# A change to a kernel

A Trainium2 kernel in Tile for eight cores. Each change is traced through the code before it is run; then its result is given, and at the end why.

## The inputs

From the reference program:

~~~python
D_MODEL = 1024
BATCH = 1
SEQ = 256
DEPTH = 2
N_A_LAYERS = DEPTH // 2
N_B_LAYERS = DEPTH - N_A_LAYERS
ALPHA = (2.0 * DEPTH) ** 0.25
BETA = (8.0 * DEPTH) ** -0.25
LN_EPS = 1e-5
ROPE_THETA = 10000.0
NEG = -1e30
RET_HEADS = 4
RET_DK = D_MODEL // RET_HEADS
RET_DV = 2 * RET_DK
RET_CHUNK = 128
NSA_HEADS = 16
NSA_GROUPS = 4
NSA_REP = NSA_HEADS // NSA_GROUPS
NSA_DH = D_MODEL // NSA_HEADS
KV_W = NSA_GROUPS * NSA_DH
CMP_LEN = 32
CMP_STRIDE = 16
CMP_HIDDEN = 256
SLC_BLOCK = 64
SLC_TOPK = 16
WINDOW = 512
Q_BLOCK = 128
FORCE_BONUS = 1e3
N_EXPERTS = 16
N_EXPERT_GROUPS = 4
EXPERTS_PER_GROUP = N_EXPERTS // N_EXPERT_GROUPS
TOP_K = 2
D_EXPERT = 512
kernel_name = 'hybrid_retnet_nsa_moe'
~~~

The reference program's inputs, by name, type and shape, before any split over the cores:

~~~text
x: bfloat16 [1, 256, 1024]
ret_w_in: bfloat16 [1, 1024, 6144]
ret_w_out: bfloat16 [1, 2048, 1024]
nsa_w_kv: bfloat16 [1024, 1536]
cmp_pe_k: bfloat16 [32, 64]
cmp_pe_v: bfloat16 [32, 64]
cmp_k_w1: bfloat16 [2048, 256]
cmp_k_w2: bfloat16 [256, 64]
cmp_v_w1: bfloat16 [2048, 256]
cmp_v_w2: bfloat16 [256, 64]
nsa_w_in: bfloat16 [1, 1024, 1072]
nsa_w_out: bfloat16 [1, 1024, 1024]
router_w: bfloat16 [1024, 16]
router_b: bfloat16 [16]
moe_w_gate: bfloat16 [2, 16, 1024, 512]
moe_w_up: bfloat16 [2, 16, 1024, 512]
moe_w_down: bfloat16 [2, 16, 512, 1024]
ln_mix_g: bfloat16 [2, 1024]
ln_mix_b: bfloat16 [2, 1024]
ln_ffn_g: bfloat16 [2, 1024]
ln_ffn_b: bfloat16 [2, 1024]
~~~

## The kernel

This version passes the check below. Parts that the changes do not touch are left out, as marked.

~~~python
import math
import numpy as np
import concourse.bass as bass
from concourse import mybir
BF = mybir.dt.bfloat16
F32 = mybir.dt.float32
ALU = mybir.AluOpType
ACTF = mybir.ActivationFunctionType
AX = mybir.AxisListType
GROUPS = [list(range(8))]
ALPHA = 4.0 ** 0.25
EPS = 1e-5
S8 = ("core_a", "core_b", "hbm")
def input_shard_spec():
    return {
        "moe_w_gate": (None, S8, None, None),
        "moe_w_up": (None, S8, None, None),
        "moe_w_down": (None, S8, None, None),
        "ret_w_out": (None, S8, None),
    }
def _tables():
    t = np.arange(256)
# ... lines 23 to 37 left out
    ident = np.eye(128)
# ... lines 39 to 46 left out
    for tt in range(2):
# ... lines 48 to 57 left out
    masks = np.concatenate([np.zeros((128, 128)), cm, cmpm.reshape(128, 32), np.zeros((128, 128)), cm.T, cmpT, tri, iota, ind, blk], 1)
    return rope, dec, mats, masks, vm
def kernel(tc, ins, outs):
# ... lines 61 to 63 left out
    def const(name, a, dt):
        return nc.inline_tensor(np.ascontiguousarray(a.astype(dt)), name=name)
# ... lines 66 to 73 left out
    with tc.sbuf_pool(name="sb", bufs=1) as sb, tc.sbuf_pool(name="wk", bufs=2) as wk, \
            tc.psum_pool(name="ps", bufs=8) as pp:
        def bank(dt=F32):
            return pp.tile([128, 512 if dt == F32 else 1024], dt, name="bank", tag="bank")
        ret_cm = tc.sbuf_pool(name="ret", bufs=1)
        rp = ret_cm.__enter__()
        mats = sb.tile([128, 256], BF, name="mats")
        xb = rp.tile([128, 2, 1024], BF, name="xb")
        xo = rp.tile([128, 256], BF, name="xo")
        rope = sb.tile([128, 4, 256], BF, name="rope")
        dec = rp.tile([128, 384], BF, name="dec")
        masks = sb.tile([128, 1184], BF, name="masks")
        vm = sb.tile([128, 2], F32, name="vm")
        wq = rp.tile([128, 8, 256], BF, name="wq")
        wkk = rp.tile([128, 8, 256], BF, name="wkk")
        wv = rp.tile([128, 8, 512], BF, name="wv")
        wg = rp.tile([128, 8, 256], BF, name="wg")
        wo = rp.tile([128, 2, 1024], BF, name="wo")
        lnraw = sb.tile([64, 128], BF, name="lnraw")
        lnrow = sb.tile([32, 256], BF, name="lnrow")
        rwb = sb.tile([128, 8, 16], BF, name="rwb")
        rbb = sb.tile([1, 16], BF, name="rbb")
        mg, mu_, md = {}, {}, {}
        def kp(ap):
            return ap.rearrange("(k p) c -> p k c", p=128)
# ... lines 99 to 116 left out
        for i, nm in enumerate(["ln_mix_g", "ln_mix_b", "ln_ffn_g", "ln_ffn_b"]):
# ... lines 118 to 123 left out
        def dep(i_, after):
            tc.add_manual_dep(i_.ins, after.ins.name, mybir.DependencyInfo(mybir.DependencyClass.Sync, mybir.DependencyReason.DATA))
        def after_(i_, prev):
            tc.add_manual_dep(i_.ins, prev.ins.name, mybir.DependencyInfo(mybir.DependencyClass.NoSync, mybir.DependencyReason.SCHED_ONLY))
        def gated(after, **kw):
            d = sy(**kw)
            if after is not None:
                tc.add_manual_dep(d.ins, after.ins.name, mybir.DependencyInfo(mybir.DependencyClass.Sync, mybir.DependencyReason.DATA))
        MW = {"g": (mg, "moe_w_gate", [128, 8, 512]), "u": (mu_, "moe_w_up", [128, 8, 512])}
        def load_moe(l, kinds, after, parts=2, only=(0, 1)):
            for kd in kinds:
                d, nm, shp = MW[kd[0]]
                e = int(kd[1])
                if 0 in only:
                    d.setdefault(l, {})[e] = sb.tile(shp, BF, name=f"{nm}{e}", tag=f"{nm}{e}")
                t = d[l][e]
                n = shp[1] // parts
                for q in only:
                    gated(after, out=t[:, q * n:q * n + n], in_=kp(ins[nm][l, e])[:, q * n:q * n + n])
        def load_down(l, after):
            md[l] = [sb.tile([128, 4, 1024], BF, name=f"moe_w_down{e}", tag=f"moe_w_down{e}") for e in range(2)]
            for q in range(2):
                for e in range(2):
                    gated(after, out=md[l][e][:, :, q * 512:q * 512 + 512], in_=kp(ins["moe_w_down"][l, e])[:, :, q * 512:q * 512 + 512])
        load_moe(0, ["g0", "u0"], None)
        ident = mats[:, 0:128]
        perm = mats[:, 128:256]
        pe_last = [None]
        def mm(*a, **kw):
            pe_last[0] = nc.tensor.matmul(*a, **kw)
            return pe_last[0]
        def transpose(*a):
            pe_last[0] = nc.tensor.transpose(*a)
            return pe_last[0]
        V, A, G = nc.vector, nc.scalar, nc.gpsimd
        ones2 = sb.tile([128, 256], BF, name="ones2")
        V.memset(ones2[:], 1.0)
        ones = sb.tile([128, 128], BF, name="ones")
        o512 = sb.tile([128, 1], BF, name="o512")
        V.memset(ones[:], 1.0)
        V.memset(o512[:], 1.0 / 512)
        a2a1_s = sb.tile([128, 2, 1024], BF, name="a2a1_s", tag="xs")
        a2a1_d = [sb.tile([128, 1024], BF, name=f"a2a1_d{i}") for i in range(2)]
        hg = [sb.tile([128, 2, 1024] if i != 1 else [128, 8, 8, 32], BF, name=f"hg{i}") for i in range(3)]
        hs = [sb.tile([128, 256], BF, name=f"hs{i}") for i in range(3)]
        hsd = sb.tile([128, 8, 32], BF, name="hsd")
        wsrc = [sb.tile([32, 8, 3], F32, name=f"wsrc{i}") for i in range(2)]
        wdst = [sb.tile([128, 2, 3], F32, name=f"wdst{i}") for i in range(2)]
        moe_s = {}
        moe_d = [[sb.tile([128, 1024], BF, name=f"moe_d{i}{j}") for j in range(2)] for i in range(2)]
        os_ = sb.tile([128, 8, 32], BF, name="os_")
        od = sb.tile([128, 8, 32], BF, name="od")
        fin_s = sb.tile([128, 256], BF, name="fin_s")
        fin_d = sb.tile([128, 8, 256], BF, name="fin_d")
        shared = [*a2a1_d, *hg, *wdst, *moe_d[0], *moe_d[1], od, fin_d]
        gb = sb.tile([128, 64], F32, name="gb")
        rwg = sb.tile([128, 2, 8, 16], F32, name="rwg")
        GB = sb.tile([128, 2, 2, 2, 256], BF, name="GB")
        ident32 = sb.tile([128, 128], F32, name="ident32")
        blk32 = sb.tile([128, 128], F32, name="blk32")
        ones32 = sb.tile([1, 128], F32, name="ones32")
        eps2 = sb.tile([1, 3], F32, name="eps2")
# ... lines 186 to 188 left out
        nhalf = sb.tile([128, 2], F32, name="nhalf")
        G.memset(nhalf[:], -0.5)
        rb32 = sb.tile([32, 16], F32, name="rb32")
        def lnp(kind, l):
            return (gb[:, kind * 32 + l * 8:kind * 32 + l * 8 + 8], gb[:, kind * 32 + 16 + l * 8:kind * 32 + 24 + l * 8])
        def bc_t(col):
            return col.unsqueeze(2).to_broadcast([128, 8, 32])
        def bc_b(row):
            return row.unsqueeze(1).to_broadcast([128, 8, 32])
        def warm(src, n):
            p = bank()
            prev = pe_last[0]
            for i in range(n):
                i_ = mm(p[:, 0:256], ones2[:, 0:128], src, start=True, stop=True)
                if i == 0 and prev is not None:
                    after_(i_, prev)
        def layer_norm(z_ps, resid, kind, l, out, out32=None, route=None, fill=0):
            z = wk.tile([128, 256], F32, name="z")
            st = wk.tile([128, 3], F32, name="st")
# ... lines 208 to 211 left out
            sq = wk.tile([128, 256], BF, name="sq")
# ... lines 213 to 220 left out
            mv = wk.tile([128, 3], F32, name="mv")
            var = wk.tile([128, 1], F32, name="var")
            V.tensor_copy(mv[:], ps[:, 0:3])
            vi = V.scalar_tensor_tensor(var[:], mv[:, 0:1], mv[:, 2:3], mv[:, 1:2], ALU.mult, ALU.add)
            rs = wk.tile([128, 1], F32, name="rs")
            G.tensor_tensor(rs[:], var[:], nhalf[:, 0:1], ALU.pow)
            t = wk.tile([128, 256], F32, name="t")
            ti = V.scalar_tensor_tensor(t[:], z[:], mv[:, 0:1], GB[:, kind, l, 0], ALU.subtract, ALU.mult)
            after_(ti, vi)
            if route is not None:
                zt = wk.tile([128, 2, 4, 32], F32, name="zt")
# ... lines 232 to 245 left out
        with tc.collective(replica_groups=GROUPS, shared_outs=[t[:] for t in shared], sems=len(shared) + 1) as cc:
            sem = dict(zip([id(t) for t in shared], cc.sems))
            fsem = cc.sems[-2:]
            def send(dst, src, pattern, kind, sizes):
                kw = {kind: pattern}
                n = cc.remote_dma_broadcast_einops(dst, src, remote_sem=sem[id(dst_t[0])], sizes=sizes, **kw)
                cc.wait_inc(sem[id(dst_t[0])], n, acquire=[dst])
            dst_t = [None]
            def xchg(dst_tile, dst, src, pattern, kind, **sizes):
                dst_t[0] = dst_tile
                send(dst, src, pattern, kind, sizes or None)
            xT = rp.tile([128, 8, 256], BF, name="xT")
            warm(ones2[:], 11)
            for a in range(2):
                for half in range(2):
                    pt = bank(BF)
                    for b in range(4):
                        transpose(pt[:, b * 128:b * 128 + 128], xb[:, a, (half * 4 + b) * 128:(half * 4 + b + 1) * 128], ident)
                    (V.tensor_copy if half == 0 else A.copy)(xT[:, half * 4:half * 4 + 4, a * 128:a * 128 + 128],
                                                             pt[:, 0:512].rearrange("p (b t) -> p b t", b=4))
            def bc2(ap):
                return ap.unsqueeze(1).to_broadcast([128, 2, 256])
            qk, pin = [], [None]
            for w, nm in ((wq, "q"), (wkk, "k")):
                p = bank()
                for b in range(2):
                    for k in range(8):
                        i_ = mm(p[:, b * 256:b * 256 + 256], w[:, k, b * 128:b * 128 + 128], xT[:, k, :], start=k == 0, stop=k == 7)
                        if pin[0] is not None:
                            after_(i_, pin[0])
                        pin[0] = None
                pin[0] = i_
                c = rp.tile([128, 2, 256], BF, name="c" + nm)
                s = rp.tile([128, 2, 256], BF, name="s" + nm)
# ... lines 280 to 282 left out
                r = rp.tile([128, 2, 256], BF, name=f"r{nm}")
# ... lines 284 to 287 left out
            vt = rp.tile([128, 2, 512], BF, name="vt")
            vs = rp.tile([128, 2], F32, name="vs")
            vmb = rp.tile([128, 2, 128], BF, name="vmb")
            pv = [bank(), bank()]
            def vproj(hf, a):
                for k in range(8):
                    i_ = mm(pv[a][:, hf * 256:hf * 256 + 256], xT[:, k, a * 128:a * 128 + 128], wv[:, k, hf * 256:hf * 256 + 256], start=k == 0, stop=k == 7)
                return i_
            vproj(0, 0)
            vproj(0, 1)
# ... lines 298 to 302 left out
            at = rp.tile([128, 384], BF, name="at")
# ... lines 304 to 308 left out
            th = rp.tile([128, 512], F32, name="th")
            A.activation(th[:], pg[:], ACTF.Tanh, scale=0.5)
            sg = rp.tile([128, 2, 256], BF, name="sg")
            V.scalar_tensor_tensor(sg[:].rearrange("p b t -> p (b t)"), th[:], 1.0, pg[:], ALU.add, ALU.mult)
            for a in range(2):
                gpin = vproj(1, a)
                A.activation(vt[:, a, :], pv[a][:], ACTF.Copy, accum_out=vs[:, a:a + 1])
                V.tensor_scalar(vmb[:, a, :], ones[:], vs[:, a:a + 1], -1.0 / 512, ALU.mult, ALU.mult)
            pt = bank(BF)
            after_(transpose(pt[:, 0:64], lnraw[:], ident[0:64, 0:64]), gpin)
            A.copy(gb[:], pt[:, 0:64])
            gbb = sb.tile([128, 64], BF, name="gbb")
            A.copy(gbb[:], pt[:, 0:64])
            pb = bank()
            mm(pb[0:32, 0:16], ones[0:1, 0:32], rbb[:], start=True, stop=True)
            V.tensor_scalar(rb32[:], pb[0:32, 0:16], 2.0, 1.0, ALU.mult, ALU.add)
            osq = rp.tile([128, 4, 256], BF, name="osq")
            pre = rp.tile([128, 2, 256], BF, name="pre")
            def tperm(ap):
                return ap.rearrange("p (a s b) -> p s a b", a=2, s=8)
            def tnat(ap):
                return ap.rearrange("p (s a b) -> p s a b", a=2, s=8)
            pob = [bank() for _ in range(4)]
            for b in range(4):
                o = pob[b][:, 0:256]
                mm(o, vt[:, 0, b * 128:b * 128 + 128], at[:, 0:256], start=True, stop=False)
                mm(o, vmb[:, 0, :], at[:, 0:256], start=False, stop=False)
            for b in (2, 3, 0, 1):
                o = pob[b][:, 128:256]
                mm(o, vt[:, 1, b * 128:b * 128 + 128], at[:, 256:384], start=False, stop=False)
                mm(o, vmb[:, 1, :], at[:, 256:384], start=False, stop=True)
            pq_ = None
            for b in (2, 3, 0, 1):
                o = tnat(pob[b][:, 0:256])
                i_ = A.activation(tperm(osq[:, b, :]), o, ACTF.Square)
                if pq_ is not None:
                    after_(i_, pq_)
                pq_ = i_
                if b < 2:
                    V.tensor_tensor(tperm(pre[:, b, :]), o, tnat(sg[:, b, :]), ALU.mult)
            sel = sb.tile([32, 32, 32], BF, name="sel_ln")
            G.tensor_copy(sel[:], ident[0:32, 0:32].unsqueeze(2).to_broadcast([32, 32, 32]))
            pbw = bank()
            for l in range(2):
                for q in range(2):
                    c = (l * 2 + q) * 16
                    for b in range(8):
                        mm(pbw[0:32, c:c + 16], gbb[:, q * 16 + l * 8 + b:q * 16 + l * 8 + b + 1].to_broadcast([128, 32]), rwb[:, b, :], start=b == 0, stop=b == 7)
                G.tensor_tensor(rwg[:, l], rwb[:], lnp(0, l)[0].unsqueeze(2).to_broadcast([128, 8, 16]), ALU.mult)
            bw = sb.tile([32, 2, 16], F32, name="bw")
            ngw = sb.tile([32, 2, 16], F32, name="ngw")
# ... lines 360 to 372 left out
            vr = rp.tile([128, 2], F32, name="vr")
            V.tensor_scalar(vr[:], pst[:, 0:2], 4.0, 4.0 * EPS, ALU.mult, ALU.add)
            rsr = rp.tile([128, 2], F32, name="rsr")
# ... lines 376 to 383 left out
            def ln_rows(kind, l):
                p = bank()
                for q in range(2):
                    for c in range(4):
                        mm(p[32 * c:32 * c + 32, q * 256:q * 256 + 256], sel[:, 8 * (2 * kind + q) + 4 * l + c, :], lnrow[:], start=True, stop=True)
                return A.copy(GB[:, kind, l].rearrange("p q f -> p (q f)"), p[:])
            lr = ln_rows(0, 0)
            after_(lr, last2)
            warm(ones2[:], 8)
            def a2a(tiles_d, tile_s):
                for j in range(2):
                    xchg(tiles_d[j], tiles_d[j][:], tile_s[:, j, :], "R (S b) f -> S (R b) f", "rearrange", b=16)
            def reduce8(tiles_d):
                p = bank()
                for j in range(2):
                    for c in range(4):
                        mm(p[32 * c:32 * c + 32, 0:256], ind[:, 32 * j:32 * j + 32], tiles_d[j][:, c * 256:c * 256 + 256],
                                      start=j == 0, stop=j == 1)
                return p[:, 0:256]
            def gather(i):
                xchg(hg[i], hg[i][:].rearrange("p r b t -> p r (b t)"), hsd[:].rearrange("p b t -> p (b t)"),
                     "R p f -> S p R f", "repeat")
            def gather_tok(i):
                n = 0
                for c in range(4):
                    n += cc.remote_dma_broadcast_einops(
                        hg[i][:, :, c * 256:c * 256 + 256], hs[i][32 * c:32 * c + 32, :], remote_sem=sem[id(hg[i])],
                        repeat="R (a b) f -> S (R b) a f", sizes=dict(a=2))
                cc.wait_inc(sem[id(hg[i])], n, acquire=[hg[i][:]])
            def router0(i, pl, mv, rs):
                x1 = wk.tile([32, 16], F32, name="x1")
                V.scalar_tensor_tensor(x1[:], ngw[:, i, :], mv[0:32, 0:1], pl[0:32, 0:16], ALU.mult, ALU.add)
                lg = wk.tile([32, 16], F32, name="lg")
                lgi = V.scalar_tensor_tensor(lg[:], x1[:], rs[0:32, :], bw[:, i, :], ALU.mult, ALU.add)
                th = wk.tile([32, 16], F32, name="aff")
                A.activation(th[:], lg[:], ACTF.Tanh, scale=0.5)
                return th, lgi
            def router(i, th):
                sl = wk.tile([32, 4, 2, 4], F32, name="sel")
                th4, rb4 = (t[:].rearrange("p (g e) -> p g e", g=4).unsqueeze(2).to_broadcast([32, 4, 2, 4]) for t in (th, rb32))
                V.tensor_tensor(sl[:], th4, rb4, ALU.add)
                s1 = sl[:, :, 0, :]
                pr = wk.tile([32, 4, 2, 4], F32, name="pr")
# ... lines 427 to 429 left out
                cp = wk.tile([32, 16, 4], F32, name="cp")
                cp4 = cp[:].rearrange("p (g e) j -> p g e j", g=4)
                V.tensor_tensor(cp4, s1.unsqueeze(2).to_broadcast([32, 4, 4, 4]), s1.unsqueeze(3).to_broadcast([32, 4, 4, 4]), ALU.is_gt)
                gs = wk.tile([32, 4], F32, name="gs")
                V.tensor_reduce(gs[:], pr[:].rearrange("p g k e -> p g (k e)"), AX.X, ALU.max)
                cn = wk.tile([32, 16], F32, name="cn")
                V.tensor_reduce(cn[:], cp[:], AX.X, ALU.add)
                gm = wk.tile([32, 1], F32, name="gm")
                V.tensor_reduce(gm[:], gs[:], AX.X, ALU.max)
                V.tensor_scalar(cn[:], cn[:], 1.5, None, ALU.is_lt)
                V.scalar_tensor_tensor(cn[:], th[:], 1.0, cn[:], ALU.add, ALU.mult)
                ge = wk.tile([32, 4, 2], F32, name="ge")
                V.tensor_scalar(ge[:], gs[:].unsqueeze(2).to_broadcast([32, 4, 2]), gm[:], None, ALU.is_ge)
                sm = wk.tile([32, 1], F32, name="sm")
                m = V.scalar_tensor_tensor(wsrc[i][:, :, 0:2], cn[:].rearrange("p (s e) -> p s e", e=2), 1.0,
                                           ge[:].rearrange("p g s -> p (g s)").unsqueeze(2).to_broadcast([32, 8, 2]), ALU.mult, ALU.mult, accum_out=sm[:])
                m = V.tensor_copy(wsrc[i][:, :, 2], sm[:].to_broadcast([32, 8]))
                xchg(wdst[i], wdst[i][:], wsrc[i][:].rearrange("p s e -> p (s e)"), "R (a b) (S e) -> S (R b) a e", "rearrange", a=2, e=3)
                return m
            iota1 = masks[:, 928:992]
            tri = masks[:, 800:928]
            ind = masks[:, 992:1056]
            G.tensor_copy(ident32[:], ident)
            G.tensor_copy(blk32[:], masks[:, 1056:1184])
            def moe(l, h):
                m4 = wk.tile([128, 4], BF, name="m4")
                V.tensor_scalar(m4[:].rearrange("p (a e) -> p a e", a=2), wdst[l][:, :, 0:2], 0.0, None, ALU.is_gt)
                pp4 = bank()
                mm(pp4[:, 0:4], tri, m4[:], start=True, stop=False)
                mm(pp4[:, 2:4], ones[:], m4[:, 0:2], start=False, stop=True)
                pcn = bank()
                mm(pcn[:, 0:2], ones[:], m4[:, 0:2], start=True, stop=False)
                mm(pcn[:, 0:2], ones[:], m4[:, 2:4], start=False, stop=True)
                warm(ones2[:], 4)
                pm = sb.tile([128, 4], BF, name=f"pm{l}")
                V.scalar_tensor_tensor(pm[:], pp4[:, 0:4], 1.0, m4[:], ALU.add, ALU.mult)
                w4 = wk.tile([128, 4], BF, name="w4")
                rc = wk.tile([128, 2], F32, name="rc")
                cnt = sb.tile([128, 1], mybir.dt.int32, name=f"cnt{l}")
                moe_s[l] = sb.tile([128, 2, 1024], BF, name=f"moe_s{l}", tag="xs")
                marks = []
                def over_round():
                    P = wk.tile([128, 2, 2, 64], BF, name="Pm")
                    PW = wk.tile([128, 2, 128], BF, name="PW")
                    pf = wk.tile([128, 4], F32, name="opf", bufs=1)
# ... lines 475 to 479 left out
                    G.tensor_tensor(PW[:].rearrange("p a (e j) -> p (a e) j", e=2), P4,
                                    w4[:].unsqueeze(2).to_broadcast([128, 4, 64]), ALU.mult)
                    xg = wk.tile([128, 8, 128], BF, name="xg")
                    for qr in range(4):
# ... lines 484 to 490 left out
                    act = wk.tile([128, 2, 4, 64], BF, name="act")
                    for e in range(2):
                        for hp in range(2):
# ... lines 494 to 501 left out
                            gu = wk.tile([128, 256], F32, name="ogu", bufs=1)
                            th = wk.tile([128, 128], F32, name="thm")
                            A.copy(gu[:], p[:, 0:256])
                            A.activation(th[:], p[:, 0:128], ACTF.Tanh, scale=0.5)
                            G.tensor_scalar(th[:], th[:], 1.0, None, ALU.add)
                            G.tensor_tensor(th[:], th[:], gu[:, 0:128], ALU.mult)
# ... lines 508 to 510 left out
                    for a in range(2):
                        transpose(pwt[:, a * 128:a * 128 + 128], PW[:, a, :], ident)
                    PWT = wk.tile([128, 2, 128], BF, name="PWT")
                    A.copy(PWT[:].rearrange("p a b -> p (a b)"), pwt[:, 0:256])
                    he = wk.tile([128, 1024], BF, name="he")
# ... lines 516 to 522 left out
                    for a in range(2):
                        for hf in range(2):
                            p = bank()
                            mm(p[:], PWT[:, a, :], he[:, hf * 512:hf * 512 + 512], start=True, stop=True)
                            ot = wk.tile([128, 512], BF, name="oot", bufs=1)
                            A.copy(ot[:], p[:])
                            dst = moe_s[l][:, a, hf * 512:hf * 512 + 512]
                            G.tensor_tensor(dst, ot[:], dst, ALU.add)
                def round_():
                    P = wk.tile([128, 2, 2, 64], BF, name="Pm")
                    PW = wk.tile([128, 2, 128], BF, name="PW")
                    P4 = P[:].rearrange("p a e j -> p (a e) j")
                    mk = V.tensor_tensor(P4, iota1.unsqueeze(1).to_broadcast([128, 4, 64]),
                                    pm[:].unsqueeze(2).to_broadcast([128, 4, 64]), ALU.is_equal)
                    V.tensor_reduce(cnt[:], pcn[:, 0:2], AX.X, ALU.max)
                    xg = wk.tile([128, 8, 128], BF, name="xg")
                    for qr in range(4):
                        p = bank()
                        for b in range(2):
                            d = (qr * 2 + b) * 128
                            for a in range(2):
                                mm(p[:, b * 128:b * 128 + 128], h[:, a, d:d + 128], P[:, a].rearrange("p e j -> p (e j)"),
                                   start=a == 0, stop=a == 1)
                        (A.copy if qr % 2 == 0 else V.tensor_copy)(xg[:, qr * 2:qr * 2 + 2, :].rearrange("p b j -> p (b j)"), p[:, 0:256])
                    V.reciprocal(rc[:], wdst[l][:, :, 2])
                    V.tensor_tensor(w4[:].rearrange("p (a e) -> p a e", a=2), wdst[l][:, :, 0:2], rc[:].unsqueeze(2).to_broadcast([128, 2, 2]), ALU.mult)
                    V.tensor_tensor(PW[:].rearrange("p a (e j) -> p (a e) j", e=2), P4,
                                    w4[:].unsqueeze(2).to_broadcast([128, 4, 64]), ALU.mult)
                    act = wk.tile([128, 2, 4, 64], BF, name="act")
                    for e in range(2):
                        for hp in range(2):
# ... lines 554 to 561 left out
                            th = wk.tile([128, 128], F32, name="thm")
                            A.activation(th[:], p[:, 0:128], ACTF.Tanh, scale=0.5)
                            V.scalar_tensor_tensor(th[:], th[:], 1.0, p[:, 0:128], ALU.add, ALU.mult)
                            V.scalar_tensor_tensor(act[:, e, hp * 2:hp * 2 + 2, :].rearrange("p a j -> p (a j)"), p[:, 128:256], 0.5, th[:], ALU.mult, ALU.mult)
# ... lines 566 to 568 left out
                    for a in range(2):
                        transpose(pwt[:, a * 128:a * 128 + 128], PW[:, a, :], ident)
                    PWT = wk.tile([128, 2, 128], BF, name="PWT")
                    V.tensor_copy(PWT[:].rearrange("p a b -> p (a b)"), pwt[:, 0:256])
# ... lines 573 to 578 left out
                    he = wk.tile([128, 1024], BF, name="he")
                    for qr in range(4):
                        (A.copy if qr % 2 == 0 else V.tensor_copy)(he[:, qr * 256:qr * 256 + 256], ph[qr // 2][:, qr % 2 * 256:qr % 2 * 256 + 256])
                    for a in range(2):
                        for hf in range(2):
                            p = bank()
                            mm(p[:], PWT[:, a, :], he[:, hf * 512:hf * 512 + 512], start=True, stop=True)
                            mk2 = (V.tensor_copy if a > hf else A.copy)(moe_s[l][:, a, hf * 512:hf * 512 + 512], p[:])
                    marks.extend([mk, mk2])
                    return nmax
                nmax = round_()
                with tc.If(nmax > 64, preferred_fallthrough_block=True):
                    for _ in range(3):
                        over_round()
                a2a(moe_d[l], moe_s[l])
                return marks
            x32 = sb.tile([128, 256], F32, name="x32")
            G.tensor_copy(x32[:], xo[:])
# ... lines 597 to 599 left out
            nq = np_.tile([128, 8, 128], BF, name="nq")
            nk = np_.tile([128, 8, 128], BF, name="nk")
            nc_ = np_.tile([128, 8, 128], BF, name="nc_")
            nvg = np_.tile([128, 8, 134], BF, name="nvg")
            w1k = np_.tile([128, 16, 256], BF, name="w1k")
            w1v = np_.tile([128, 16, 256], BF, name="w1v")
            w2k = np_.tile([128, 2, 64], BF, name="w2k")
            w2v = np_.tile([128, 2, 64], BF, name="w2v")
            peraw = np_.tile([32, 128], BF, name="peraw")
            nwo = np_.tile([128, 8, 1024], BF, name="nwo")
            wkv, win = ins["nsa_w_kv"], ins["nsa_w_in"]
            def nsa_loads(m):
                gated(m, out=rope[:, 2:4], in_=c_rope3[:, 2:4])
                gated(m, out=masks[:, 0:800], in_=c_masks[:, 0:800])
                for off, part in ((0, 0), (64, 1)):
                    gated(m, out=nc_[:, :, off:off + 64], in_=kp(wkv[:, bass.ds(head * 64 + part * 256, 64)]))
                gated(m, out=nq[:], in_=kp(win[0, :, bass.ds(pid * 128, 128)]))
                for off, part in ((0, 2), (64, 4)):
                    gated(m, out=nk[:, :, off:off + 64], in_=kp(wkv[:, bass.ds(head * 64 + part * 256, 64)]))
                gated(m, out=peraw[0:16, :], in_=ins["cmp_pe_k"][:, :].rearrange("(k a) d -> k (a d)", a=2))
                gated(m, out=peraw[16:32, :], in_=ins["cmp_pe_v"][:, :].rearrange("(k a) d -> k (a d)", a=2))
            def load_w1(m, t, nm):
                for q in range(2):
                    gated(m, out=t[:, q * 8:q * 8 + 8], in_=kp(ins[nm][:, :])[:, q * 8:q * 8 + 8])
            def nsa_loads2(m):
                load_w1(m, w1k, "cmp_k_w1")
                for off, part in ((0, 3), (64, 5)):
                    gated(m, out=nvg[:, :, off:off + 64], in_=kp(wkv[:, bass.ds(head * 64 + part * 256, 64)]))
                gated(m, out=nvg[:, :, 128:134], in_=kp(win[0, :, bass.ds(pid * 6 + 1024, 6)]))
            a2a(a2a1_d, a2a1_s)
            h32 = [sb.tile([128, 256], F32, name=f"h32_{i}") for i in range(3)]
            load_moe(0, ["g1"], prep)
            load_moe(0, ["u1"], prep, only=(0,))
            def ln_route(i, z, resid):
                out = []
                def go(th):
                    gather_tok(2 * i)
                    out.append(router(i, th))
                layer_norm(z, resid, 0, i, hs[2 * i], h32[2 * i], route=(lambda pl, mv, rs: router0(i, pl, mv, rs), go))
                return out[0]
            m = ln_route(0, reduce8(a2a1_d), x32)
            for kl in ((1, 0), (0, 1), (1, 1)):
# ... lines 642 to 650 left out
            for j in range(2):
                transpose(pt[:, j * 128:j * 128 + 128], hs[1][:, j * 128:j * 128 + 128], ident)
            m = V.tensor_copy(hsd[:].rearrange("p (c j) t -> p j c t", j=2), pt[:, 0:256].rearrange("p (j c t) -> p j c t", j=2, c=4))
            gather(1)
# ... lines 655 to 661 left out
            H = hg[1]
            pt = bank(BF)
            dep(transpose(pt[:, 0:32], peraw[:], ident[0:32, 0:32]), m)
            kcd = np_.tile([128, 2, 8, 18], BF, name="kcd")
            pe4 = pt[:, 0:32].rearrange("p (i o j) -> p i o j", i=2, o=2)
# ... lines 667 to 669 left out
            def proj(p, c0, w, m=128):
                for k in range(8):
                    mm(p[0:m, c0:c0 + 256].rearrange("p (r t) -> p r t", r=8), w[:, k, :], H[:, :, k, :], start=k == 0, stop=k == 7)
# ... lines 673 to 675 left out
            hr = np_.tile([128, 8, 256], BF, name="hr")
            for tt in range(2):
                (A.copy if tt else G.tensor_copy)(hr[:, :, tt * 128:tt * 128 + 128].rearrange("p b (r t) -> p b r t", r=4),
                                                  H[:, tt * 4:tt * 4 + 4].rearrange("p r b t -> p b r t"))
            proj(bc_, 0, nc_)
            xc = np_.tile([64, 256], BF, name="xc")
            A.copy(xc[:], pcv[0:64])
            def even(ap, o):
                return ap.rearrange("p (n j o) -> p j n o", j=8, o=2)[:, :, :, o]
            vz = np_.tile([128, 2, 2, 65], BF, name="vz")
            V.memset(vz[:, :, :, 64:65], 1.0)
            vcm = np_.tile([16, 65], BF, name="vcm")
            V.memset(vcm[:], 0.0)
            V.memset(vcm[:, 64:65], 1.0)
            kcm = np_.tile([64, 16], BF, name="kcm")
            V.memset(kcm[:], 0.0)
            V.tensor_copy(kcd[64:128, 1, :, 1:17], even(pcv[64:128], 1))
            proj(bq_, 0, nq)
            mm(pcr[0:64], perm[0:64, 0:64], xc[:], start=True, stop=True)
            A.copy(kcd[0:64, 1, :, 1:17], even(pcv[64:128], 0))
            xq = np_.tile([128, 256], BF, name="xq")
            A.copy(xq[:], pq)
            tcv = np_.tile([64, 2, 256], BF, name="tcv")
# ... lines 699 to 702 left out
            proj(bk_, 0, nk)
            mm(pqr, perm, xq[:], start=True, stop=True)
            xk = np_.tile([128, 256], BF, name="xk")
            A.mul(xk[:], pk, 0.125)
            tq = np_.tile([128, 2, 256], BF, name="tq")
            G.tensor_tensor(tq[:, 0], xq[:], cosn, ALU.mult)
            V.tensor_tensor(tq[:, 1], pqr, sinn, ALU.mult)
            qd = np_.tile([128, 2, 256], BF, name="qd")
            tk = np_.tile([128, 2, 256], BF, name="tk")
            G.tensor_tensor(tk[:, 0], xk[:], cosn, ALU.mult)
            kz = np_.tile([128, 256], BF, name="kz")
            gt = np_.tile([128, 2, 6], F32, name="gt")
            def vals(tt):
                p = bank()
                for k in range(8):
                    mm(p[:, 0:134], hr[:, k, tt * 128:tt * 128 + 128], nvg[:, k, :], start=k == 0, stop=k == 7)
                A.copy(vz[:, tt, :, 0:64], p[:, 0:128].rearrange("p (b d) -> p b d", b=2))
                A.activation(gt[:, tt, :], p[:, 128:134], ACTF.Tanh, scale=0.5)
                G.tensor_scalar(gt[:, tt, :], gt[:, tt, :], 0.5, 0.5, ALU.mult, ALU.add)
                G.tensor_scalar(gt[:, tt, 0:6:3], gt[:, tt, 0:6:3], vm[:, tt:tt + 1], None, ALU.mult)
            vals(0)
            mm(pkr, perm, xk[:], start=True, stop=True)
            ps, sT, nm, PT = {}, {}, {}, {}
            def score_mask(tt):
                n = 128 * (tt + 1)
                for br in range(2):
                    p = bank()
                    ps[tt, br] = p[:].rearrange("p (h k) -> p h k", h=2)[:, :, 0:n]
                    mm(ps[tt, br], ident, masks[:, 256 - n:256].unsqueeze(1).to_broadcast([128, 2, n]), start=True, stop=False)
            def score(tt):
                n = 128 * (tt + 1)
                for h in range(2):
                    for br in range(2):
                        r = slice(br * 64, br * 64 + 64)
                        mm(ps[tt, br][:, h, :], qd[r, h, tt * 128:tt * 128 + 128], kz[r, 0:n], start=False, stop=h == 1)
            def rowmax(tt, br):
                nm[tt, br] = np_.tile([128, 2], BF, name=f"nm{tt}{br}")
                return V.tensor_reduce(nm[tt, br][:], ps[tt, br], AX.X, ALU.max, negate=True)
            def score_t(tt):
                nk_ = tt + 1
                mk_ = masks[:, 544 - 128 * nk_:544].rearrange("p (k q) -> p k q", k=nk_).unsqueeze(2).to_broadcast([128, nk_, 2, 128])
                for br in range(2):
                    sT[tt, br] = bank()[:, 0:256 * nk_].rearrange("p (k h q) -> p k h q", k=nk_, h=2)
                    mm(sT[tt, br], ident, mk_, start=True, stop=False)
                for kt in range(nk_):
                    for br in range(2):
                        r = slice(br * 64, br * 64 + 64)
                        mm(sT[tt, br][:, kt], kz[r, kt * 128:kt * 128 + 128], qd[r, :, tt * 128:tt * 128 + 128], start=False, stop=False)
            def expo(tt, br):
                nk_ = tt + 1
                for h in range(2):
                    mm(sT[tt, br][:, :, h, :], nm[tt, br][:, h:h + 1].to_broadcast([128, 128]),
                       ident.unsqueeze(1).to_broadcast([128, nk_, 128]), start=False, stop=h == 1)
                PT[tt, br] = np_.tile([128, nk_, 2, 128], BF, name=f"PT{tt}{br}")
                A.activation(PT[tt, br][:], sT[tt, br], ACTF.Exp)
            score_mask(1)
            ph = bank()
            def hidden(i, w1):
                for hb in range(2):
                    c = (i * 2 + hb) * 32
                    for k in range(16):
                        o = k // 8
                        mm(ph[:, c + 16 * o:c + 16 * o + 16], w1[:, k, hb * 128:hb * 128 + 128], kcd[:, i, k % 8, 2 * o:2 * o + 16], start=k % 8 == 0, stop=k % 8 == 7)
            hidden(0, w1k)
            hidden(1, w1v)
            V.tensor_tensor(tk[:, 1], pkr, sinn, ALU.mult)
            V.tensor_tensor(kz[:], tk[:, 0], tk[:, 1], ALU.add)
            for h in range(2):
                for r in range(2):
                    i_, o_ = slice(h * 64, h * 64 + 64), slice(r * 64, r * 64 + 64)
                    V.tensor_tensor(qd[o_, h, :], tq[i_, 0], tq[i_, 1], ALU.add)
            score(1)
            ph4 = ph[:, 0:128].rearrange("p (c o n) -> p c o n", c=4, o=2)
            phs = np_.tile([128, 4, 16], F32, name="phs")
            V.tensor_copy(phs[:], ph4[:, :, 0, :])
            bias = np_.tile([128, 4], F32, name="bias")
            V.tensor_tensor(bias[:], phs[:, :, 0], ph4[:, :, 1, 15], ALU.add)
            u = np_.tile([128, 4, 15], F32, name="u")
            V.tensor_tensor(u[:], phs[:, :, 1:16], ph4[:, :, 1, 0:15], ALU.add)
            V.tensor_tensor(u[:], u[:], bias[:].unsqueeze(2).to_broadcast([128, 4, 15]), ALU.add)
            u2 = np_.tile([128, 4, 15], F32, name="u2")
            V.tensor_tensor(u2[:], u[:], u[:], ALU.mult)
            V.tensor_scalar(u2[:], u2[:], 0.044715, 1.0, ALU.mult, ALU.add)
            u2i = V.tensor_tensor(u2[:], u2[:], u[:], ALU.mult)
            A.activation(u2[:], u2[:], ACTF.Tanh, scale=math.sqrt(2.0 / math.pi))
            ca = np_.tile([128, 4, 15], BF, name="ca")
            score_t(1)
            order = [u2i]
            def dve(i_):
                after_(i_, order[0])
                order[0] = i_
            dve(rowmax(1, 0))
            score_mask(0)
            score(0)
            dve(V.scalar_tensor_tensor(ca[:], u2[:], 1.0, u[:], ALU.add, ALU.mult))
            dve(rowmax(1, 1))
            expo(1, 0)
            pcx = bank()
            for hb in range(2):
                mm(pcx[0:64, 0:15], w2k[:, hb, :], ca[:, hb, :], start=hb == 0, stop=hb == 1)
            for hb in range(2):
                mm(pcx[64:79, 16:80], ca[:, 2 + hb, :], w2v[:, hb, :], start=hb == 0, stop=hb == 1)
            A.mul(kcm[:, 0:15], pcx[0:64, 0:15], 0.0625)
            A.mul(vcm[0:15, 0:64], pcx[64:79, 16:80], 0.5)
            vals(1)
            dve(rowmax(0, 0))
            pc4 = pcx[:, 128:192].rearrange("p (h a n) -> p h a n", a=2, h=2)
            mm(pc4, ident, masks[:, 256:288].rearrange("p (a n) -> p a n", a=2).unsqueeze(1).to_broadcast([128, 2, 2, 16]), start=True, stop=False)
            for h in range(2):
                for tt in range(2):
                    mm(pc4[:, h, tt, :], qd[0:64, h, tt * 128:tt * 128 + 128], kcm[:], start=False, stop=tt + h == 2)
            nmc = np_.tile([128, 4], BF, name="nmc")
            dve(V.tensor_reduce(nmc[:], pcx[:, 128:192].rearrange("p (c n) -> p c n", c=4), AX.X, ALU.max, negate=True))
            dve(rowmax(0, 1))
            expo(1, 1)
            sTc = bank()[0:16, :]
            mm(sTc.rearrange("p (h a) -> p h a", h=2), ident[0:16, 0:16],
               masks[0:16, 544:800].unsqueeze(1).to_broadcast([16, 2, 256]), start=True, stop=False)
            mm(sTc.rearrange("p (h a) -> p h a", h=2), kcm[:], qd[0:64], start=False, stop=False)
            score_t(0)
            for c in range(4):
                mm(sTc[:, c * 128:c * 128 + 128], nmc[:, c:c + 1].to_broadcast([128, 16]), ident, start=False, stop=c == 3)
            PTc = np_.tile([16, 2, 2, 128], BF, name="PTc")
            A.activation(PTc[:].rearrange("p h a q -> p (h a q)"), sTc, ACTF.Exp)
            expo(0, 0)
            expo(0, 1)
            po_ = {}
            for tt in (1, 0):
                po_[tt] = bank()[:, 0:390].rearrange("p (g h d) -> p g h d", g=3, h=2)
                for br in range(2):
                    for h in range(2):
                        for kt in range(tt + 1):
                            mm(po_[tt][:, br + 1, h, :], PT[tt, br][:, kt, h, :], vz[:, kt, br, :], start=kt == 0, stop=kt == tt)
                for h in range(2):
                    mm(po_[tt][:, 0, h, :], PTc[:, h, tt, :], vcm[:], start=True, stop=True)
            gw = np_.tile([128, 2, 3, 2], F32, name="gw")
            for tt in (1, 0):
                V.reciprocal(gw[:, tt], po_[tt][:, :, :, 64])
                V.tensor_tensor(gw[:, tt], gw[:, tt], gt[:, tt, :].rearrange("p (h g) -> p g h", h=2), ALU.mult)
            for tt in (1, 0):
                ow = np_.tile([128, 3, 2, 64], BF, name=f"ow{tt}")
                V.tensor_tensor(ow[:], po_[tt][:, :, :, 0:64], gw[:, tt].unsqueeze(3).to_broadcast([128, 3, 2, 64]), ALU.mult)
                pot = bank()
                for g in range(3):
                    mm(pot[:, 0:128], ow[:, g].rearrange("p h d -> p (h d)"), ident, start=g == 0, stop=g == 2)
                if tt == 0:
                    warm(ow[:].rearrange("p g h d -> p (g h d)")[:, 0:256], 6)
                osx = os_[:].rearrange("p s t -> p (s t)")[:, tt * 128:tt * 128 + 128]
                m = (A.copy if tt else V.tensor_copy)(osx, pot[:, 0:128])
            xchg(od, od[:], os_[:], "R p S f -> S p R f", "rearrange")
            load_moe(1, ["g1"], m)
# ... lines 854 to 862 left out
            for half in range(2):
                hp = slice(half * 64, half * 64 + 64)
                n = cc.remote_dma_broadcast_einops(fin_d[hp], fin_s[hp, :], remote_sem=fsem[half], repeat="R p f -> S p R f")
                cc.wait_inc(fsem[half], n, acquire=[fin_d[hp]])
            for c in range(4):
                (sy if c % 2 else ac)(out=outs[0][0].rearrange("(r t) d -> t r d", t=32)[:, :, c * 256:c * 256 + 256], in_=fin_d[32 * c:32 * c + 32])
        nsa_cm.__exit__(None, None, None)
~~~

## The check

Each version is built for the chip and then run in the instruction-level simulator with its race detector on. The run must end, and the outputs must be finite and agree with the reference within bounds. A version can fail by a data race, a semaphore race, a deadlock, NaN or inf, wrong values, a read of memory that it has not written, or a refusal by the build. The simulator fills memory that was never written with NaN and refuses most reads of bytes that still belong to an earlier tile. Tile gives a tile its slot at its first write; tiles of one tag take their slots in the order in which the code first writes them, while other ready work may be reordered; a deadlock over slots is found when the kernel is built.

## Change 1, to the kernel above

~~~diff
--- before.py
+++ after.py
@@ -722,40 +722,56 @@
                 G.tensor_scalar(gt[:, tt, 0:6:3], gt[:, tt, 0:6:3], vm[:, tt:tt + 1], None, ALU.mult)
             vals(0)
             mm(pkr, perm, xk[:], start=True, stop=True)
-            ps, sT, nm, PT = {}, {}, {}, {}
-            def score_mask(tt):
-                n = 128 * (tt + 1)
-                for br in range(2):
-                    p = bank()
-                    ps[tt, br] = p[:].rearrange("p (h k) -> p h k", h=2)[:, :, 0:n]
-                    mm(ps[tt, br], ident, masks[:, 256 - n:256].unsqueeze(1).to_broadcast([128, 2, n]), start=True, stop=False)
-            def score(tt):
-                n = 128 * (tt + 1)
+            nm, PT = {}, {}
+            cmq = masks[:, 128:256].unsqueeze(1).to_broadcast([128, 2, 128])
+            cmk = masks[:, 416:544].unsqueeze(1).to_broadcast([128, 2, 128])
+            def rowmax(key, p, n):
+                nm[key] = np_.tile([128, n], BF, name=f"nm{key}")
+                return V.tensor_reduce(nm[key][:], p, AX.X, ALU.max, negate=True)
+            def score1():
+                p = [bank()[:].rearrange("p (h k) -> p h k", h=2) for _ in range(2)]
                 for h in range(2):
                     for br in range(2):
                         r = slice(br * 64, br * 64 + 64)
-                        mm(ps[tt, br][:, h, :], qd[r, h, tt * 128:tt * 128 + 128], kz[r, 0:n], start=False, stop=h == 1)
-            def rowmax(tt, br):
-                nm[tt, br] = np_.tile([128, 2], BF, name=f"nm{tt}{br}")
-                return V.tensor_reduce(nm[tt, br][:], ps[tt, br], AX.X, ALU.max, negate=True)
-            def score_t(tt):
-                nk_ = tt + 1
-                mk_ = masks[:, 544 - 128 * nk_:544].rearrange("p (k q) -> p k q", k=nk_).unsqueeze(2).to_broadcast([128, nk_, 2, 128])
+                        mm(p[br][:, h, :], qd[r, h, 128:256], kz[r, :], start=h == 0, stop=False)
                 for br in range(2):
-                    sT[tt, br] = bank()[:, 0:256 * nk_].rearrange("p (k h q) -> p k h q", k=nk_, h=2)
-                    mm(sT[tt, br], ident, mk_, start=True, stop=False)
-                for kt in range(nk_):
+                    mm(p[br][:, :, 128:256], ident, cmq, start=False, stop=True)
+                return p
+            def score_t1():
+                p = [bank()[:].rearrange("p (k h q) -> p k h q", k=2, h=2) for _ in range(2)]
+                for kt in range(2):
                     for br in range(2):
                         r = slice(br * 64, br * 64 + 64)
-                        mm(sT[tt, br][:, kt], kz[r, kt * 128:kt * 128 + 128], qd[r, :, tt * 128:tt * 128 + 128], start=False, stop=False)
-            def expo(tt, br):
-                nk_ = tt + 1
+                        mm(p[br][:, kt], kz[r, kt * 128:kt * 128 + 128], qd[r, :, 128:256], start=kt == 0, stop=False)
+                for br in range(2):
+                    mm(p[br][:, 1], ident, cmk, start=False, stop=False)
+                return p
+            def score0(t):
+                p = bank()[:].rearrange("p (g h k) -> p g h k", g=2, h=2)
+                for br in range(2):
+                    r = slice(br * 64, br * 64 + 64)
+                    if t:
+                        mm(p[:, br], kz[r, 0:128], qd[r, :, 0:128], start=br == 0, stop=False)
+                    else:
+                        for h in range(2):
+                            mm(p[:, br, h, :], qd[r, h, 0:128], kz[r, 0:128], start=br + h == 0, stop=False)
+                    mm(p[:, br], ident, cmk if t else cmq, start=False, stop=not t and br == 1)
+                return p
+            def expo1(p, br):
                 for h in range(2):
-                    mm(sT[tt, br][:, :, h, :], nm[tt, br][:, h:h + 1].to_broadcast([128, 128]),
-                       ident.unsqueeze(1).to_broadcast([128, nk_, 128]), start=False, stop=h == 1)
-                PT[tt, br] = np_.tile([128, nk_, 2, 128], BF, name=f"PT{tt}{br}")
-                A.activation(PT[tt, br][:], sT[tt, br], ACTF.Exp)
-            score_mask(1)
+                    mm(p[:, :, h, :], nm[br + 1][:, h:h + 1].to_broadcast([128, 128]),
+                       ident.unsqueeze(1).to_broadcast([128, 2, 128]), start=False, stop=h == 1)
+                PT[1, br] = np_.tile([128, 2, 2, 128], BF, name=f"PT1{br}")
+                A.activation(PT[1, br][:], p, ACTF.Exp)
+            def expo0(p):
+                for br in range(2):
+                    for h in range(2):
+                        c = br * 2 + h
+                        mm(p[:, br, h, :], nm[0][:, c:c + 1].to_broadcast([128, 128]), ident, start=False, stop=c == 3)
+                pt0 = np_.tile([128, 2, 2, 128], BF, name="PT0")
+                A.activation(pt0[:], p, ACTF.Exp)
+                for br in range(2):
+                    PT[0, br] = pt0[:, br].unsqueeze(1)
             ph = bank()
             def hidden(i, w1):
                 for hb in range(2):
@@ -771,7 +787,7 @@
                 for r in range(2):
                     i_, o_ = slice(h * 64, h * 64 + 64), slice(r * 64, r * 64 + 64)
                     V.tensor_tensor(qd[o_, h, :], tq[i_, 0], tq[i_, 1], ALU.add)
-            score(1)
+            ps1 = score1()
             ph4 = ph[:, 0:128].rearrange("p (c o n) -> p c o n", c=4, o=2)
             phs = np_.tile([128, 4, 16], F32, name="phs")
             V.tensor_copy(phs[:], ph4[:, :, 0, :])
@@ -786,17 +802,19 @@
             u2i = V.tensor_tensor(u2[:], u2[:], u[:], ALU.mult)
             A.activation(u2[:], u2[:], ACTF.Tanh, scale=math.sqrt(2.0 / math.pi))
             ca = np_.tile([128, 4, 15], BF, name="ca")
-            score_t(1)
+            sT1 = score_t1()
             order = [u2i]
             def dve(i_):
                 after_(i_, order[0])
                 order[0] = i_
-            dve(rowmax(1, 0))
-            score_mask(0)
-            score(0)
+            dve(rowmax(1, ps1[0], 2))
+            ps0 = score0(False)
+            sT0 = score0(True)
+            sTc = bank()[0:16, :]
+            sTc3 = sTc.rearrange("p (h a) -> p h a", h=2)
+            mm(sTc3, ident[0:16, 0:16], masks[0:16, 544:800].unsqueeze(1).to_broadcast([16, 2, 256]), start=True, stop=False)
             dve(V.scalar_tensor_tensor(ca[:], u2[:], 1.0, u[:], ALU.add, ALU.mult))
-            dve(rowmax(1, 1))
-            expo(1, 0)
+            dve(rowmax(2, ps1[1], 2))
             pcx = bank()
             for hb in range(2):
                 mm(pcx[0:64, 0:15], w2k[:, hb, :], ca[:, hb, :], start=hb == 0, stop=hb == 1)
@@ -804,28 +822,23 @@
                 mm(pcx[64:79, 16:80], ca[:, 2 + hb, :], w2v[:, hb, :], start=hb == 0, stop=hb == 1)
             A.mul(kcm[:, 0:15], pcx[0:64, 0:15], 0.0625)
             A.mul(vcm[0:15, 0:64], pcx[64:79, 16:80], 0.5)
-            vals(1)
-            dve(rowmax(0, 0))
+            expo1(sT1[0], 0)
             pc4 = pcx[:, 128:192].rearrange("p (h a n) -> p h a n", a=2, h=2)
             mm(pc4, ident, masks[:, 256:288].rearrange("p (a n) -> p a n", a=2).unsqueeze(1).to_broadcast([128, 2, 2, 16]), start=True, stop=False)
             for h in range(2):
                 for tt in range(2):
                     mm(pc4[:, h, tt, :], qd[0:64, h, tt * 128:tt * 128 + 128], kcm[:], start=False, stop=tt + h == 2)
+            mm(sTc3, kcm[:], qd[0:64], start=False, stop=False)
             nmc = np_.tile([128, 4], BF, name="nmc")
             dve(V.tensor_reduce(nmc[:], pcx[:, 128:192].rearrange("p (c n) -> p c n", c=4), AX.X, ALU.max, negate=True))
-            dve(rowmax(0, 1))
-            expo(1, 1)
-            sTc = bank()[0:16, :]
-            mm(sTc.rearrange("p (h a) -> p h a", h=2), ident[0:16, 0:16],
-               masks[0:16, 544:800].unsqueeze(1).to_broadcast([16, 2, 256]), start=True, stop=False)
-            mm(sTc.rearrange("p (h a) -> p h a", h=2), kcm[:], qd[0:64], start=False, stop=False)
-            score_t(0)
+            dve(rowmax(0, ps0.rearrange("p g h k -> p (g h) k"), 4))
+            expo1(sT1[1], 1)
             for c in range(4):
                 mm(sTc[:, c * 128:c * 128 + 128], nmc[:, c:c + 1].to_broadcast([128, 16]), ident, start=False, stop=c == 3)
             PTc = np_.tile([16, 2, 2, 128], BF, name="PTc")
             A.activation(PTc[:].rearrange("p h a q -> p (h a q)"), sTc, ACTF.Exp)
-            expo(0, 0)
-            expo(0, 1)
+            vals(1)
+            expo0(sT0)
             po_ = {}
             for tt in (1, 0):
                 po_[tt] = bank()[:, 0:390].rearrange("p (g h d) -> p g h d", g=3, h=2)
~~~

### Trace

1. The diff, hunk by hunk.
 - Helpers: `score_mask/score/score_t/expo` become `score1`, `score_t1`, `score0(t)`, `expo1`, `expo0`. Masks are added after the scores and only on the diagonal block. `ps` and `sT` go. SBUF names are now `nm0` [128,4], `nm1`, `nm2`, `PT10`, `PT11`, `PT0`.
 - `score_mask(1)` before `ph` goes, so `ph` is written before the score banks.
 - `score1()` and `score_t1()` return lists of two banks. `score0(False)`, `score0(True)` and the first `sTc` matmul move ahead of `pcx`.
 - `vals(1)` moves behind both `expo1` calls. The three tt=0 row maxima and exponentials merge into one each.
 - No semaphore, DMA or remote transfer is touched.

2. Mask columns. The concatenation gives zeros 0:128, cm 128:256, cmpm 256:288, zeros 288:416, cm.T 416:544, cmpT 544:800. For tt=1 the old mask was `masks[:, 0:256]`, that is zeros then cm; the new code adds `cmq` = 128:256 to `p[br][:, :, 128:256]` only. The transposed one was 288:544, zeros for kt=0 and cm.T for kt=1; now `cmk` goes to `p[br][:, 1]`. For tt=0 the old slices were 128:256 and 416:544, the same as `cmq` and `cmk`. Only additions of zero are dropped, and score plus mask has the same sum as mask plus score.

3. Do the accumulation bits work in `score1`? First trip h=0, br=0: columns 0:256 of bank p[0], `start=h == 0` true, so the whole bank's bits clear and 0:256 are set. h=0, br=1 does so in p[1]. h=1 writes 256:512 with start False: the bits are clear, so it overwrites, and no stale value enters. The mask then covers 128:256 and 384:512, where bits are set, so it adds. The Trainium skill's PSUM page states both halves: the clear covers the 2 KiB bank, and a flagless matmul overwrites where the bit is clear. Nothing restarts the bank between.

4. `score_t1`: kt=0 starts columns 0:256 of each bank, kt=1 overwrites 256:512, and `cmk` adds on `[:, 1]`. `expo1` then adds over `p[:, :, h, :]`, h=0 and h=1, both kt, all bits set. The final stop is at h=1.

5. `score0(False)`: br=0, h=0 starts columns 0:128 (`br + h == 0`); h=1 overwrites 128:256; the mask adds on 0:256. br=1: h=0 and h=1 have start False and overwrite 256:384 and 384:512; the mask adds with stop. `score0(True)`: br=0 starts 0:256, the mask adds, br=1 overwrites 256:512, the mask adds. There is exactly one start per bank, so the second branch does not erase the first branch's bits. Reordering would break this, but two TensorE instructions on the same bank of one tile keep queue order.

6. Row tiles. br=0 contracts over partitions 0:64 and br=1 over 64:128. In `score1` and `score_t1` they go to different banks p[0] and p[1], so their overlap is harmless. In `score0` both land in one bank, and the PSUM page of the Trainium skill says different row tiles writing one bank at once raise an error or give wrong sums. Is br=1's matmul ever next to br=0's? The sequence is: rows 0:64 scores, then `mm(p[:, br], ident, cmk if t else cmq, ...)` with K=128, then rows 64:128 scores, then K=128 again. The mask matmul sits inside the br loop, uses all four row groups, and stands between the two tiles in bank queue order. It occupies the rows of both, and matmuls complete in program order, so the upper and lower tiles have no window to run side by side. A full-array write following or preceding a half-array one in one bank is not a pair of tiles of one tiling mode. The remaining doubt is how strictly the checker treats this sequence.

7. Shapes. `score0(True)`: lhsT `kz[r, 0:128]` [64,128], rhs `qd[r, :, 0:128]` [64,2,128], out `p[:, br]` [128,2,128]; 256 columns. `score0(False)`: out `p[:, br, h, :]` [128,128] with rhs `kz[r, 0:128]`. `rowmax(0, ps0.rearrange("p g h k -> p (g h) k"), 4)` gives column br*2+h, and `expo0` reads `c = br * 2 + h`. Keys 1 and 2 are written from `ps1[0]` and `ps1[1]` and read as `nm[br + 1]`. They match.

8. `PT[0, br] = pt0[:, br].unsqueeze(1)` is [128,1,2,128]; the consumer reads `PT[tt, br][:, kt, h, :]` with kt=0 only, since `range(tt + 1)` is one trip. It yields [128,128] with k on partitions, as `vz[:, 0, br, :]` needs. `PT1{br}` stays [128,2,2,128] in kt, h, q order.

9. Slots, 8 banks. First writes in order: `ph`, ps1 a, ps1 b, sT1 a, sT1 b, ps0, sT0, sTc: exactly 8. Banks from before (`vals(0)`, `pkr`, `pqr`, `pk`) are drained by ScalarE and VectorE work that does not need these tiles; `kz` and `qd`, which `score1` needs, already require the projections' drains. The ninth, `pcx`, can take `ph`, whose last reader is the first `u` add, or ps1 a after `rowmax(1, ...)`.

10. Is there a cycle through the DVE chain? u2i, `rowmax(1)`, ca, `rowmax(2)`, nmc, `rowmax(0)`. `rowmax(1)` needs only ps1 a. `ca` needs the Tanh. `pcx` needs `ca` and a slot free by then. `nmc` needs `pc4`, which needs `kcm`, from `pcx`. `rowmax(0)` needs ps0, written before pcx. `expo1(sT1[0], 0)` stands on PE before `pc4` and needs `nm1`, which precedes `ca`; `expo1(sT1[1], 1)` needs `nm2`, ahead of `nmc`. `expo0` needs nm0, last in the chain. No edge points backward.

11. Later banks: `vals(1)` can use ps1 a, `po_[1]` ps1 b, `po_[0]` sT1 a, the two `pot` sT1 b and ps0, `warm` the next. Each one's readers stand earlier in the code. `pcx` itself ends with `nmc`.

12. `vals(1)` moved: it writes `vz[:, 1]` and `gt[:, 1]`. First readers are the `po_[1]` matmuls and `gw`, both later. `hr` is complete from before.

13. `sTc` early start: K=16 ident, columns 0:512 on 16 partitions, start True. Then `mm(sTc3, kcm[:], qd[0:64], ...)` after the `kcm` `A.mul`, then four nmc columns, stop at c=3, then Exp. It has its own bank, so the `pc4` start in `pcx` does not reach its bits. Between K=16 and K=64 both begin at partition 0.

14. Space: `PT0` is 1024 B against two former tiles of 512 B, and the `nm` tiles shrink in number. Removed names `ps`, `sT` have no printed reader afterwards; lines 854–862 are left out.

15. Weighing: no fault was followed to a failure. The riskiest new access is br=1's row tile writing the bank that br=0's used in `score0`; the line that closes it is the K=128 mask matmul inside the br loop. Second is overwriting on cleared bits with start False, closed by the single start per bank. The forecast is that it will pass, with a small remainder for a bank conflict.

Verdict before the run: it passes the check (chance of passing: 86 in 100).

### Result

The version failed with a data race.

~~~text
concourse.bass_interp.WorkerRaceCondition: Worker process crashed during simulation: 1 (exit code 1), 2 (exit code 1), 3 (exit code 1), 4 (exit code 1), 5 (exit code 1), 6 (exit code 1), 7 (exit code 1), 8 (exit code 1)
Worker 1 raised bass_rust.PsumBankConflict: PSUM bank conflict (core 0): PE WRITE(bank_1907) and the earlier PE WRITE(bank_1907) both use PSUM bank 3, partitions 0-31, and nothing orders them: the earlier instruction is PE instruction #1140 and engine PE is only synchronized with PE instructions through #984. PSUM collision: two Tensor Engine matmuls from different row tiles (stationary operands at SBUF partitions 0 and 64, tiling mode 64x128) write the same PSUM bank quadrant (partitions 0-127 and 0-127) without ordering. The PE array runs different row tiles of one tiling mode concurrently;  [cut]
Prior Instruction I-1909 :  PE Matmult out=[dt.float32@bank_1907_set+128:[[512, 128], [1, 128]]] in=[dt.bfloat16@kz_1789_set:[[256, 64], [1, 128]], dt.bfloat16@qd_1786_set+256:[[512, 64], [1, 128]]] start_tensor_calc=False stop_tensor_calc=False tile_size=(64, 128) tile_position=(0, 0) ldweights=False  layer=timed_kernel
Current Instruction I-1911 :  PE Matmult out=[dt.float32@bank_1907_set+256:[[512, 128], [1, 128]]] in=[dt.bfloat16@kz_1789_set+16384:[[256, 64], [1, 128]], dt.bfloat16@qd_1786_set+32768:[[512, 64], [1, 128]]] start_tensor_calc=False stop_tensor_calc=False tile_size=(64, 128) tile_position=(64, 0) ldweights=False  layer=timed_kernel
Prior Instruction Traceback:
File "kernel.py", line 811, in kernel
ps0 = score0(False)
File "kernel.py", line 757, in score0
mm(p[:, br, h, :], qd[r, h, 0:128], kz[r, 0:128], start=br + h == 0, stop=False)
File "kernel.py", line 153, in mm
pe_last[0] = nc.tensor.matmul(*a, **kw)
~~~

## Trying a fix

Step 6 named this hazard, then wrongly cleared it. I-1909 is `score0(False)` at br=0, h=1 (columns from 128, row tile 0); I-1911 is br=1, h=0 (columns from 256, row tile 64). Both write `bank_1907`. I-1910 between them is the K=128 mask matmul: it gives queue order, but the detector counts no synchronization past #984. The change set this off by packing both branches into `p = bank()[:].rearrange("p (g h k) -> p g h k", g=2, h=2)`; `score0(True)` repeats it. Each row tile needs its own bank, as in `score1`, `score_t1` and the passing version. Both forms of `score0` therefore get two banks, and the tt=0 maximum and exponential, which spanned the shared bank, run per branch. The later masking on the diagonal block stays. `pc4` and `sTc` use only `qd[0:64]`.

~~~diff
--- before.py
+++ after.py
@@ -748,13 +748,13 @@
                 return p
             def score0(t):
-                p = bank()[:].rearrange("p (g h k) -> p g h k", g=2, h=2)
+                p = [bank()[:, 0:256].rearrange("p (h k) -> p h k", h=2) for _ in range(2)]
                 for br in range(2):
                     r = slice(br * 64, br * 64 + 64)
                     if t:
-                        mm(p[:, br], kz[r, 0:128], qd[r, :, 0:128], start=br == 0, stop=False)
+                        mm(p[br], kz[r, 0:128], qd[r, :, 0:128], start=True, stop=False)
                     else:
                         for h in range(2):
-                            mm(p[:, br, h, :], qd[r, h, 0:128], kz[r, 0:128], start=br + h == 0, stop=False)
-                    mm(p[:, br], ident, cmk if t else cmq, start=False, stop=not t and br == 1)
+                            mm(p[br][:, h, :], qd[r, h, 0:128], kz[r, 0:128], start=h == 0, stop=False)
+                    mm(p[br], ident, cmk if t else cmq, start=False, stop=not t)
                 return p
             def expo1(p, br):
@@ -765,11 +765,9 @@
                 A.activation(PT[1, br][:], p, ACTF.Exp)
             def expo0(p):
+                pt0 = np_.tile([128, 2, 2, 128], BF, name="PT0")
                 for br in range(2):
                     for h in range(2):
-                        c = br * 2 + h
-                        mm(p[:, br, h, :], nm[0][:, c:c + 1].to_broadcast([128, 128]), ident, start=False, stop=c == 3)
-                pt0 = np_.tile([128, 2, 2, 128], BF, name="PT0")
-                A.activation(pt0[:], p, ACTF.Exp)
-                for br in range(2):
+                        mm(p[br][:, h, :], nm[3 * br][:, h:h + 1].to_broadcast([128, 128]), ident, start=False, stop=h == 1)
+                    A.activation(pt0[:, br], p[br], ACTF.Exp)
                     PT[0, br] = pt0[:, br].unsqueeze(1)
             ph = bank()
@@ -832,5 +830,6 @@
             nmc = np_.tile([128, 4], BF, name="nmc")
             dve(V.tensor_reduce(nmc[:], pcx[:, 128:192].rearrange("p (c n) -> p c n", c=4), AX.X, ALU.max, negate=True))
-            dve(rowmax(0, ps0.rearrange("p g h k -> p (g h) k"), 4))
+            dve(rowmax(0, ps0[0], 2))
+            dve(rowmax(3, ps0[1], 2))
             expo1(sT1[1], 1)
             for c in range(4):
~~~

Each score bank now sees one half-height row tile plus full-height matmuls, a mix that the passing version also has. The new risk is slots: through `pcx` there are eleven banks for eight slots. The last three can follow `ph`, `ps1[0]` and `ps1[1]`, whose readers, the `u` adds, `rowmax(1, ...)` and `rowmax(2, ...)`, need none of those three banks except that `rowmax(2, ...)` follows `ca`, which precedes `pcx` anyway. `nm3` adds one tiny tile. A pass is likely. Chance of passing: 85 in 100.

The patched version passed the check.

The run confirms that one bank per row tile in both forms of `score0` passes the check; the patched version was not run on a chip. It cures the fault by keeping the two row tiles in separate banks, not by ordering their writes. A bank per row tile is therefore one remedy and not the only one, as the try put it: writes to one bank that are really synchronized are allowed too. The two extra banks also mean that more tiles must wait for a slot. It gives up the merged tt=0 row maximum and exponential, now one per branch. The `score0(True)` half was not tested alone. That I-1910 is the mask matmul is read from the code order, since the message does not print it. The printed code shows no other place to mend.

## Why change 1 failed

The deciding rule is in the message, and the Trainium skill's PSUM page agrees: different row tiles cannot access one PSUM bank at the same time, and software must synchronize them. Disjoint columns do not help, and queue order is not that synchronization. Before the change `score` and `score_t` gave each branch its own bank through `ps[tt, br]` and `sT[tt, br]`, so no bank received both row tiles.

Whether a chip would be harmed here is not settled by the run: adjacent row tiles collide there, but whether a full-array matmul between them keeps them apart was not tested.

The trace in hindsight. Step 6 reached the right place and closed it wrongly. It said the mask matmul "stands between the two tiles in bank queue order" and that the tiles "have no window to run side by side". That a K=128 matmul acts as a barrier was assumed. In-order completion does not supply it: the TensorE page of the Trainium skill reports matmuls in different row groups running concurrently while still completing in program order.

Step 6 also set aside the half-array and full-array neighbours as not "a pair of tiles of one tiling mode". The pair to compare was the two half-array writes on either side, which are of one mode.

The diff showed the contrast: `score1` and `score_t1` still write `p[br]`, one bank per branch. Of the score functions, only `score0` put both row tiles into one bank.

Step 5's accumulation reasoning stands, and its "keep queue order" is true, but queue order alone does not keep two row tiles from running at once. Step 15 repeated the false closure. Step 1 has two slips that do not bear on the fault: the old code had two row maxima and two exponentials for tt=0, not three, and its `score(0)` already stood ahead of `pcx`.

To carry over. When a change lets matmuls of one tiling mode, whose operands start at different row-tile partitions (here 0 and 64), write one PSUM bank in the same 32-partition quadrants, check that a real synchronization orders them, or give each row tile its own bank. Do not count queue order, or a full-array matmul between them, as that ordering unless a rule says it is.
